# A change to a kernel

A Trainium2 kernel in Tile. Each change is traced through the code before it is run; then its result is given, and at the end why.

## The inputs

From the reference program:

~~~python
D_MODEL = 1024
BATCH = 1
SEQ = 1024
DEPTH = 1
NSA_HEADS = 8
NSA_KV_HEADS = 2
NSA_GROUP = NSA_HEADS // NSA_KV_HEADS
HEAD_DIM = 64
CMP_BLOCK = 32
CMP_STRIDE = 16
CMP_HIDDEN = 256
SEL_BLOCK = 64
SEL_TOPK = 8
WINDOW = 256
WIN_QBLOCK = 128
FORCE_SCORE = 1.0e4
RET_HEADS = 4
RET_QK_DIM = 64
RET_V_DIM = 128
RET_CHUNK = 128
D_FF = 4 * D_MODEL
ROPE_THETA = 10000.0
EPS = 1e-6
NEG_INF = -1.0e30
NSA_Q_DIM = NSA_HEADS * HEAD_DIM
NSA_KV_DIM = NSA_KV_HEADS * HEAD_DIM
NSA_GATE_DIM = 3 * NSA_HEADS
RET_QK_WIDTH = RET_HEADS * RET_QK_DIM
RET_V_WIDTH = RET_HEADS * RET_V_DIM
MIX_WIDTH = NSA_Q_DIM + RET_V_WIDTH
IN_SIZES = [NSA_Q_DIM, NSA_KV_DIM, NSA_KV_DIM, NSA_KV_DIM, NSA_KV_DIM, NSA_KV_DIM, NSA_KV_DIM,
            NSA_GATE_DIM, RET_QK_WIDTH, RET_QK_WIDTH, RET_V_WIDTH, RET_V_WIDTH]
IN_WIDTH = sum(IN_SIZES)
kernel_name = "hybrid_nsa_retention_sqrelu"
_drawn_inputs = setup_inputs
def setup_inputs(seed: int = 0) -> dict:
    key = jax.random.key(seed)
    ks = jax.random.split(key, 16)
    nrm = lambda k, shape, s: jax.random.normal(k, shape, jnp.float32) * s
    L = DEPTH
    return {
        "x": nrm(ks[0], (BATCH, SEQ, D_MODEL), 1.0),
        "ln1_w": 1.0 + nrm(ks[1], (L, D_MODEL), 0.02),
        "w_in": nrm(ks[2], (L, D_MODEL, IN_WIDTH), D_MODEL ** -0.5),
        "q_norm_w": 1.0 + nrm(ks[3], (L, HEAD_DIM), 0.02),
        "k_norm_w": 1.0 + nrm(ks[4], (L, 3, HEAD_DIM), 0.02),
        "cmp_pe_k": nrm(ks[5], (L, CMP_BLOCK, HEAD_DIM), 0.02),
        "cmp_pe_v": nrm(ks[6], (L, CMP_BLOCK, HEAD_DIM), 0.02),
        "cmp_wk1": nrm(ks[7], (L, CMP_BLOCK * HEAD_DIM, CMP_HIDDEN), (CMP_BLOCK * HEAD_DIM) ** -0.5),
        "cmp_wk2": nrm(ks[8], (L, CMP_HIDDEN, HEAD_DIM), CMP_HIDDEN ** -0.5),
        "cmp_wv1": nrm(ks[9], (L, CMP_BLOCK * HEAD_DIM, CMP_HIDDEN), (CMP_BLOCK * HEAD_DIM) ** -0.5),
        "cmp_wv2": nrm(ks[10], (L, CMP_HIDDEN, HEAD_DIM), CMP_HIDDEN ** -0.5),
        "ret_norm_w": 1.0 + nrm(ks[11], (L, RET_HEADS, RET_V_DIM), 0.02),
        "w_out": nrm(ks[12], (L, MIX_WIDTH, D_MODEL), MIX_WIDTH ** -0.5),
        "ln2_w": 1.0 + nrm(ks[13], (L, D_MODEL), 0.02),
        "w_up": nrm(ks[14], (L, D_MODEL, D_FF), D_MODEL ** -0.5),
        "w_down": nrm(ks[15], (L, D_FF, D_MODEL), D_FF ** -0.5),
    }
def setup_inputs(seed=0):
    import zlib
    import numpy as np
    out = dict(_drawn_inputs(seed))
    spreads = {}
    factors = {'ln1_w': 2.973,
     'q_norm_w': 8.0,
     'k_norm_w': 8.0,
     'cmp_pe_k': 26.662,
     'cmp_pe_v': 64.0,
     'ret_norm_w': 6.565,
     'ln2_w': 9.545}
    for name, (base, spread) in spreads.items():
        noise = np.random.default_rng([zlib.crc32(name.encode()), seed]).standard_normal(out[name].shape)
        drawn = base * np.exp(spread * noise) if base else spread * noise
        out[name] = __import__('jax').numpy.asarray(drawn.astype(out[name].dtype))
    for name, factor in factors.items():
        out[name] = (out[name] * factor).astype(out[name].dtype)
    return out
~~~

## The kernel

This version passes the check below. Parts that the changes do not touch are left out, as marked.

~~~python
import itertools
import math
from contextlib import ExitStack, nullcontext
import numpy as np
import concourse.bass as bass
import concourse.tile as tile
from concourse import mybir
from concourse._compat import with_exitstack
F32 = mybir.dt.float32
F32R = mybir.dt.float32r
I32 = mybir.dt.int32
AF = mybir.ActivationFunctionType
ALU = mybir.AluOpType
AX = mybir.AxisListType
PSUM = bass.MemoryType.PSUM
DRAM = bass.MemoryType.DRAM
S = 1024
D = 1024
NK = 8
NH = 8
NT = 8
FF = 4096
# ... lines 23 to 32 stand in the diff
RETW = 22
NVEC = 26
def weave(main, side, ratio):
    due = 0.0
    for _ in main:
        due += ratio
        while due >= 1.0:
            due -= 1.0
            if next(side, "end") == "end":
                due = -1e9
    for _ in side:
        pass
def blend(a, b, side, ratio):
    due = 0.0
    while True:
        x, y = next(a, "end"), next(b, "end")
        if x == "end" and y == "end":
            return
        due += ratio
        while due >= 1.0:
            due -= 1.0
            next(side, None)
def alternate(a, b):
    while True:
        x, y = next(a, "end"), next(b, "end")
        if x == "end" and y == "end":
            return
        yield
def staggered(gens):
    old = iter(())
    for g in gens:
        for step in g:
            yield
            if step == "tail":
                break
            next(old, None)
        yield from old
        old = g
    yield from old
def chain(*gens):
    for g in gens:
        yield from g
@with_exitstack
def hybrid_layer(ctx, tc, xT, x, wfm, wv, vecs, pe, w1, w2, w_out, w_up, w_down,
                 ident_d, bones_d, tabs, cmask_d, cau_d, win_d, tri_d, rowm_d, selc_d, out):
    nc = tc.nc
    dram = ctx.enter_context(tc.tile_pool(name="dram", bufs=1, space=DRAM))
    top = ctx.enter_context(tc.tile_pool(name="top", bufs=1))
    cst = ctx.enter_context(tc.tile_pool(name="cst", side="right", bufs=1))
    anchor = []
    def paced():
        return tc.issue_after(anchor[0]) if anchor else nullcontext()
    banks = ctx.enter_context(tc.tile_pool(name="banks", reuse_waits="tile", bufs=1, space=PSUM))
    class Ring:
        def widen(self):
            self.banks = itertools.cycle(BANKS["A2"] + BANKS["S2"][:2])
        def __init__(self, name):
            self.banks = itertools.cycle(BANKS[name])
        def tile(self, shape, dtype, name, tag=None):
            return banks.tile(shape, dtype, name=name, tag=f"bank{next(self.banks)}")
    def const(name, src, shape, pool):
        t = pool.tile(shape, F32, name=name)
        nc.gpsimd.dma_start(t, src)
        return t
    vec = top.tile([128, NVEC], F32, name="vec")
    nc.sync.dma_start(vec, vecs)
    ones = top.tile([128, 128], F32, name="ones")
    nc.vector.memset(ones, 1.0)
    dC = dram.tile([128, 2, 2, S + 64], F32R, name="dC")
    dK = dram.tile([128, 2, 2, S], F32R, name="dK")
    dQ = [dram.tile([128, 2, 2, S], F32R, name=f"dQ{g}") for g in range(2)]
    dRQ = dram.tile([128, 2, 2, S], F32R, name="dRQ")
    dRK = dram.tile([128, 2, 2, S], F32R, name="dRK")
# ... lines 106 to 111 stand in the diff
    nr1 = cst.tile([128, NT], F32, name="nr1")
    r1sq64 = cst.tile([128, NT], F32, name="r1sq64")
    gates = cst.tile([128, NT, 24], F32, name="gates")
    kcy = cst.tile([128, 2, 2, 64], F32R, name="kcy")
    vcs = [cst.tile([128, 2, 2, 64], F32R, name=f"vcs{g}") for g in range(2)]
    def head(d, h, part):
        return d[32 * h:32 * h + 32, part]
    def move(dst, src, q=None):
        return (q or nc.sync).dma_start(dst.bitcast(F32), src.bitcast(F32)).ins
    def fetch(tile, d, h, ts, swap=0):
        for part in range(2):
            at = 64 * (part ^ swap)
            move(tile[at:at + 64], head(d, h, part)[:, :, ts])
    def sub_lo(lo, src, hi, eng=nc.vector):
        eng.tensor_tensor(lo, src, hi.bitcast(F32), op=ALU.subtract)
    def rsqrt(pool, v, shape, tag):
        y = pool.tile(shape, F32, name=tag + "_y", tag=tag + "_y")
        a = pool.tile(shape, F32, name=tag + "_a", tag=tag + "_a")
        nc.vector.tensor_scalar(y.bitcast(I32), v.bitcast(I32), scalar1=-0.5, scalar2=1597463007.0,
                                op0=ALU.mult, op1=ALU.add)
        for n in range(3):
            nc.vector.tensor_tensor(a, y, y, op=ALU.mult)
            nc.vector.scalar_tensor_tensor(a, a, -0.5, v, op0=ALU.mult, op1=ALU.mult)
            nc.vector.scalar_tensor_tensor(v if n == 2 else y, a, 1.5, y, op0=ALU.add, op1=ALU.mult)
    st = ExitStack()
    xp = st.enter_context(tc.tile_pool(name="xp", reuse_waits="tile", bufs=1))
    wp = st.enter_context(tc.tile_pool(name="wp", reuse_waits="tile", bufs=WBUF))
    stage = ExitStack()
    sb = stage.enter_context(tc.tile_pool(name="sb", reuse_waits="tile", bufs=2))
    xhi = [xp.tile([128, S], F32R, name=f"xhi{k}") for k in range(NK)]
    xlo = [xp.tile([128, S], F32R, name=f"xlo{k}") for k in range(NK)]
    order = [("C", 0), ("C", 2), ("KW", 0), ("C", 1), ("C", 3), ("KW", 1), ("KW", 2), ("KW", 3)] + [
        (n, c) for n in ("V", "Q0", "Q1", "RQ", "RK", "RG0", "RVA", "RVB", "RG1") for c in range(4)]
    chunks = {}
    def ahead():
        if len(chunks) < len(order):
            key = order[len(chunks)]
            chunks[key] = load_chunk(*key)
    def load_chunk(name, c):
        shape = [128, 4, 128] if name in TAB else [128, 2, 280 if name == "V" else 256]
        n = shape[1] * shape[2]
        src = wv[c] if name == "V" else wfm[PIECES.index(name), c]
        raw = wp.tile([128, 560], F32, name=f"wr_{name}{c}", tag="wraw", bufs=RBUF)
        hi = wp.tile([128, 560], F32R, name=f"wh_{name}{c}", tag="whi")
        lo = wp.tile([128, 560], F32R, name=f"wl_{name}{c}", tag="wlo")
        nc.sync.dma_start(raw[:, :n], src)
        nc.scalar.copy(hi[:, :n], raw[:, :n])
        sub_lo(lo[:, :n], raw[:, :n], hi[:, :n], nc.vector if name in ("C", "KW") else nc.gpsimd)
        return [w[:, :n].rearrange("p (k c) -> p k c", k=shape[1]) for w in (hi, lo)]
    def prep_x(k):
        raw = xr.tile([128, S], F32, name=f"xraw{k}", tag="raw")
        for h in range(2):
            ts = slice(512 * h, 512 * h + 512)
            nc.sync.dma_start(raw[:, ts], xT[k][:, ts])
            nc.scalar.activation(xhi[k][:, ts], raw[:, ts], AF.Copy, scale=vec[:, k:k + 1])
            nc.vector.scalar_tensor_tensor(xlo[k][:, ts], raw[:, ts], vec[:, k:k + 1], xhi[k][:, ts].bitcast(F32),
                                           op0=ALU.mult, op1=ALU.subtract)
        return raw
    def add_squares(k, raw, acc):
        sq = acc if k == 0 else xr.tile([128, S], F32, name=f"xsq{k}", tag="xsq", bufs=2)
        nc.scalar.activation(sq, raw, AF.Square)
        if k:
            nc.vector.tensor_tensor(acc, acc, sq, op=ALU.add)
    def stats(acc):
        ssum = pms.tile([128, NT], F32, name="ssum", tag="pt")
        for t in range(NT):
            nc.tensor.matmul(ssum[:, t:t + 1], acc[:, 128 * t:128 * t + 128], ones[:, 0:1], start=True, stop=True)
        nc.vector.tensor_scalar(r1, ssum, scalar1=1.0 / D, scalar2=EPS, op0=ALU.mult, op1=ALU.add)
        rsqrt(cst, r1, [128, NT], "r1n")
        nc.vector.tensor_tensor(r1sq, r1, r1, op=ALU.mult)
        nc.vector.tensor_scalar(nr1, r1, scalar1=-1.0, scalar2=None, op0=ALU.mult)
        nc.vector.tensor_scalar(r1sq64, r1sq, scalar1=1.0 / 64, scalar2=None, op0=ALU.mult)
    def mm3(ps, name, t, k, half):
        wh, wl = (w[:, k % 4] for w in chunks[name, 2 * t + k // 4])
        ts = slice(half * 512, half * 512 + 512)
        nc.tensor.matmul(ps, wh, xhi[k][:, ts], start=k == 0, stop=False)
        nc.tensor.matmul(ps, wh, xlo[k][:, ts], start=False, stop=False)
        nc.tensor.matmul(ps, wl, xhi[k][:, ts], start=False, stop=k == NK - 1)
# ... lines 190 to 196 left out
    def drain_rope(name, half, pA, pB):
        t0 = half * 4
        ts = slice(half * 512, half * 512 + 512)
# ... lines 200 to 202 left out
        t2 = sb.tile([128, 512], F32, name=f"t2_{name}{half}", tag="t2", bufs=1)
        t3 = sb.tile([128, 512], F32, name=f"t3_{name}{half}", tag="t3")
        t4 = sb.tile([128, 512], F32, name=f"t4_{name}{half}", tag="t4", bufs=1)
        if name in WCOL:
            raw = sb.tile([128, 2, 512], F32, name=f"raw_{name}{half}", tag="raw")
            sq = sb.tile([128, 2, 512], F32, name=f"sq_{name}{half}", tag="sq", bufs=1)
            for j, p in ((0, pA), (1, pB)):
                nc.scalar.copy(raw[:, j], p)
                nc.scalar.activation(sq[:, j], p, AF.Square)
            ss = pms.tile([128, 4, 4], F32, name=f"ss_{name}{half}", tag="pt")
            nc.gpsimd.tensor_tensor(sq[:, 0], sq[:, 0], sq[:, 1], op=ALU.add)
            for t in range(4):
                nc.tensor.matmul(ss[:, t], sq[:, 0, t * 128:(t + 1) * 128], bones, start=True, stop=True)
            s = sb.tile([128, 4, 4], F32, name=f"s_{name}{half}", tag="s")
            nc.vector.tensor_tensor(s, ss, r1sq64[:, t0:t0 + 4, None].broadcast_to([128, 4, 4]),
                                    op=ALU.mult)
            nc.vector.tensor_scalar(s, s, scalar1=EPS, scalar2=None, op0=ALU.add)
            rsqrt(sb, s, [128, 4, 4], "sn")
            nc.vector.scalar_tensor_tensor(
                s, s, -0.125 if name[0] == "Q" else 1.0,
                r1[:, t0:t0 + 4, None].broadcast_to([128, 4, 4]), op0=ALU.mult, op1=ALU.mult)
# ... lines 224 to 231 left out
            wa, wb = vec[:, WCOL[name]:WCOL[name] + 1], vec[:, WCOL[name] + 1:WCOL[name] + 2]
            a, b = raw[:, 0], raw[:, 1]
            nc.vector.tensor_tensor(a, a, bc, op=ALU.mult)
            nc.vector.tensor_tensor(b, b, bc, op=ALU.mult)
            for o, u, w, tb in ((t1, a, wa, cos), (t2, b, wb, sin), (t3, b, wb, cos), (t4, a, wa, sin)):
                nc.vector.scalar_tensor_tensor(o, u, w, tb, op0=ALU.mult, op1=ALU.mult)
        else:
            for o, u, tb in ((t1, pA, cos), (t4, pA, sin), (t2, pB, sin), (t3, pB, cos)):
                nc.vector.tensor_tensor(o, u, tb, op=ALU.mult)
        nc.vector.tensor_tensor(t1, t1, t2, op=ALU.subtract)
        nc.vector.tensor_tensor(t3, t3, t4, op=ALU.add)
        dst = {"C": dC, "KW": dK, "Q0": dQ[0], "Q1": dQ[1], "RQ": dRQ, "RK": dRK}[name]
        for j, o in ((0, t1), (1, t3)):
            stg = sb.tile([128, 2, 512], F32R, name=f"stg_{name}{half}{j}", tag="stg", bufs=SB)
            nc.scalar.copy(stg[:, 0], o)
            sub_lo(stg[:, 1], o, stg[:, 0])
            move(dst[:, :, j, ts], stg, nc.gpsimd)
    def fm_piece(name, pp=None):
        load_tables(name)
        pp = pp or {}
        for t in range(2):
            for h in range(2):
                if (t, h) in pp:
                    continue
                p = pp[t, h] = pacc.tile([128, 512], F32, name=f"a_{name}{t}{h}", tag="acc")
                for k in range(NK):
# ... lines 258 to 260 left out
                    if k % 2:
                        yield
                if t:
                    drain_rope(name, h, pp[0, h], p)
                    yield
    def tm_piece(name):
        n = 280 if name == "V" else 256
        for t in range(NT):
            p = pacc.tile([128, 512], F32, name=f"a_{name}{t}", tag="acc")
            tk = slice(t * 128, t * 128 + 128)
            for k in range(NK):
                wh, wl = (c[:, k % 2, :n] for c in chunks[name, k // 2])
                with paced():
                    nc.tensor.matmul(p[:, :n], xhi[k][:, tk], wh, start=k == 0, stop=False)
                    nc.tensor.matmul(p[:, :n], xhi[k][:, tk], wl, start=False, stop=False)
                    nc.tensor.matmul(p[:, :n], xlo[k][:, tk], wh, start=False, stop=k == NK - 1)
                if k % 2 and t == 7:
                    ahead()
                if k % 2:
                    yield
# ... lines 281 to 307 left out
    def compress():
# ... lines 309 to 314 left out
        for j in range(2):
            for kv in range(2):
                dst, src = [w[:, kv, :, j] for w in (w2h, w2l)], w2r[:, kv]
                if kv == 0:
                    dst = [w.rearrange("p f (i j) -> p f i j", j=2) for w in dst]
                    src = src.rearrange("p f (j i) -> p f i j", j=2)
                nc.scalar.copy(dst[0], src)
                sub_lo(dst[1], src, dst[0])
        for kv in range(2):
            ext = cp.tile([128, 2, 2, S + 64], F32R, name=f"ext{kv}", tag="ext", bufs=1)
            for g in range(2):
                for hl in range(2):
                    src = head(dC, 2 * kv + g, hl)
# ... lines 328 to 330 left out
            for hf in range(2):
                ps = pcp.tile([128, 2, 2, 66], F32, name=f"cps{kv}{hf}", tag="pt")
                for i in range(16):
                    if i % 4 == 0:
                        raw = cp.tile([128, 4, 128], F32, name=f"w1r{kv}{hf}{i}", tag="w1r", bufs=3)
# ... lines 336 to 339 left out
                        wh = cp.tile([128, 4, 128], F32R, name=f"w1h{kv}{hf}{i}", tag="w1h", bufs=3)
                        wl = cp.tile([128, 4, 128], F32R, name=f"w1l{kv}{hf}{i}", tag="w1l", bufs=3)
# ... lines 342 to 348 left out
                lo = cp.tile([128, 2, 66], F32, name=f"clo{kv}{hf}", tag="clo")
# ... lines 350 to 383 left out
    def retention(h, hf):
        half = slice(512 * hf, 512 * hf + 512)
# ... lines 386 to 402 left out
        for i in range(2):
# ... lines 404 to 429 left out
            for e in range(2):
                if c:
                    nc.tensor.matmul(yc[:, e], rq[:, t0 + 128 * e:t0 + 128 * e + 128], sh, start=True, stop=False)
                for kt in range(e + 1):
                    cs = slice(256, 384) if kt else slice(128 * e, 128 * e + 128)
# ... lines 435 to 468 left out
        for _ in range(2):
# ... lines 470 to 480 left out
    with ExitStack() as s1:
        pacc = Ring("A1")
        pcp = Ring("C1")
        pms = Ring("M1")
        first = [("C", 0, 0), ("C", 1, 0), ("KW", 0, 0), ("C", 0, 1), ("C", 1, 1), ("KW", 0, 1)][:5]
        ps = {f: pacc.tile([128, 512], F32, name="a_%s%d%d" % f, tag="acc") for f in first}
        with tc.tile_pool(name="xr", side="right", reuse_waits="tile", bufs=XBUF) as xr:
            acc = xr.tile([128, S], F32, name="xacc", bufs=1)
            for k in range(NK):
                for _ in range({0: 1, 2: 3, 4: 2}.get(k, 0)):
                    ahead()
                raw = prep_x(k)
# ... lines 493 to 516 left out
        with tc.tile_pool(name="cp", reuse_waits="tile", bufs=2) as cp:
# ... lines 518 to 520 left out
        ak = late.enter_context(tc.tile_pool(name="ak", side="right", reuse_waits="tile", bufs=3))
        ae = late.enter_context(tc.tile_pool(name="ae", side="right", reuse_waits="tile", bufs=1))
        def load_k(g, half):
            out = []
            ts = slice(512 * half, 512 * half + 512)
# ... lines 526 to 547 left out
        for half in range(2):
            keys[0, half] = load_k(0, half)
        qs = {0: load_q(0, 3)}
        for half in range(2):
# ... lines 552 to 560 left out
    def attention(other):
# ... lines 562 to 613 left out
        def scores(g, J, r, q, res):
            h = 4 * g + r
            ks, kw = ([keys.get((g, half), (None, None))[br] for half in range(2)] for br in range(2))
            sm = ap.tile([128, 3, 2, 2], F32, name=f"rs{J}{h}", tag="rs", bufs=4)
            mn = ap.tile([128, 2, 3], F32, name=f"mn{J}{h}", tag="mn", bufs=4)
            for u in range(2):
# ... lines 620 to 624 left out
                for col in range(0, n, 512):
# ... lines 626 to 628 left out
                    if n <= 512:
                        parts = [(0, n, cau[:, 512 - n:512], False)]
                    else:
                        m = w if col + w < n else w - 128
                        blocks = biases[g, J][:, u, col // 64:(col + m) // 64]
                        parts = [(0, m, blocks, True)] if m else []
                        if m < w:
                            parts.append((m, 128, cau[:, 384:512], False))
                    for o, m, msk, rep in parts:
                        src, dst = ps[:, o:o + m], buf[:, col + o:col + o + m]
                        if rep:
                            msk = msk[:, :, None].broadcast_to([128, m // 64, 64])
                            src = src.rearrange("p (j k) -> p j k", k=64)
                            dst = dst.rearrange("p (j k) -> p j k", k=64)
                        nc.vector.tensor_tensor_reduce(
                            out=dst, in0=src, in1=msk, scale=1.0,
                            scalar=3.0e38 if step == 0 else mn[:, u, (step - 1) % 2:(step - 1) % 2 + 1],
                            op0=ALU.add, op1=ALU.min, accum_out=mn[:, u, step % 2:step % 2 + 1])
                        step += 1
                    yield
                fin = (step - 1) % 2
                nc.scalar.activation(buf[:, :n], buf[:, :n], AF.Exp, scale=-1.0,
# ... lines 651 to 654 left out
                nc.vector.tensor_tensor_reduce(
                    out=buf[:, 1024:1024 + m], in0=ps[:, :m], in1=winm[:, 384 - m:384], scale=1.0,
                    scalar=3.0e38, op0=ALU.add, op1=ALU.min, accum_out=mn[:, u, 2:3])
                nc.scalar.activation(buf[:, 1024:1024 + m], buf[:, 1024:1024 + m], AF.Exp, scale=-1.0,
                                     bias=mn[:, u, 2:3], accum_out=sm[:, 0, u, 1:2])
                res.append((buf, n, m))
                yield
            nc.vector.reciprocal(sm[:, 1], sm[:, 0])
            nc.vector.tensor_tensor(sm[:, 2], sm[:, 1], gates[:, 2 * J:2 * J + 2, 8 + h:24:8], op=ALU.mult)
            for u, (buf, n, m) in enumerate(res):
                nc.gpsimd.tensor_scalar(buf[:, :n], buf[:, :n], scalar1=sm[:, 2, u, 0:1], scalar2=1.0,
                                        op0=ALU.mult, op1=ALU.mult)
                nc.gpsimd.tensor_scalar(buf[:, 1024:1024 + m], buf[:, 1024:1024 + m],
                                        scalar1=sm[:, 2, u, 1:2], scalar2=1.0, op0=ALU.mult, op1=ALU.mult)
            yield
        def split_T(pt, w, nm):
            th = ap.tile([128, 512], F32R, name=f"th{nm}", tag="th", bufs=TBUF)
            tl = ap.tile([128, 512], F32R, name=f"tl{nm}", tag="tl", bufs=TBUF)
            nc.scalar.copy(th[:, :w], pt[:, :w])
            sub_lo(tl[:, :w], pt[:, :w], th[:, :w])
            return th, tl
        def cmp_T(g, J, rp_):
# ... lines 677 to 682 left out
            nc.scalar.copy(ch, pt[:, :256])
            sub_lo(cl, pt[:, :256], ch)
            return ch, cl
        box = {}
        def values(g, J, r, res):
# ... lines 688 to 691 left out
            for kt in range(2 * J + 2):
                us = [u for u in range(2) if kt <= 2 * J + u]
                work.append((kt, 0, us, [128 * kt] * len(us)))
            for kt in range(max(0, 2 * J - 2), 2 * J + 2):
                us = [u for u in range(2) if max(0, 2 * J + u - 2) <= kt <= 2 * J + u]
                work.append((kt, 1, us, [1024 + 128 * (kt - max(0, 2 * J + u - 2)) for u in us]))
            banks = [[]]
            used = 0
            for item in work:
                if used + 128 * len(item[2]) > 512:
                    banks.append([])
                    used = 0
                banks[-1].append((used, item))
# ... lines 705 to 707 left out
            def product():
                bank, parts, last = todo.pop(0)
                for n, (o, (kt, br, us, cols)) in enumerate(bank):
                    cs = slice(128 * us[0], 128 * us[-1] + 128)
                    end = last and n == len(bank) - 1
                    for q in parts:
                        mm = nc.tensor.matmul(po[:, cs], vals[g, kt // 4][:, kt % 4, br], q[:, o:o + 128 * len(us)],
                                              start=False, stop=end and q is parts[1])
                anchor[:] = [mm.ins]
            for i, bank in enumerate(banks):
                pt = ppt.tile([128, 512], F32, name=f"pt{J}{h}{i}", tag="pt")
                for o, (kt, br, us, cols) in bank:
                    for u, c in zip(us, cols):
                        nc.tensor.transpose(pt[:, o:o + 128], res[u][0][:, c:c + 128], ident)
                        o += 128
                todo.append((bank, split_T(pt, o, f"{J}{h}{i}"), i == len(banks) - 1))
# ... lines 724 to 726 left out
                elif len(todo) > 3:
                    product()
                yield
            while todo:
                product()
                yield
            finish(J, h, po)
            yield
        def finish(J, h, po):
            hp, e = divmod(h, 2)
            if e == 0:
                box["m"] = ap.tile([128, 256], F32, name=f"mh{J}{hp}", tag="mh", bufs=1)
                box["t"] = ap.tile([128, 256], F32, name=f"mt{J}{hp}", tag="mt", bufs=1)
            mh, tmp = box["m"], box["t"]
            sl = slice(64 * e, 64 * e + 64)
            nc.scalar.copy(tmp[sl], po[64:128])
            nc.vector.tensor_tensor(mh[sl], po[0:64], tmp[sl], op=ALU.add)
            if e:
                m2 = ap.tile([128, 2, 256], F32R, name=f"m2{J}{hp}", tag="m2", bufs=1)
                nc.scalar.copy(m2[:, 0], mh)
                sub_lo(m2[:, 1], mh, m2[:, 0], nc.gpsimd)
                move(dMix[hp][:, :, 256 * J:256 * J + 256], m2, nc.gpsimd)
                stored.add((hp, J))
        before = [iter(())] * 2
        for _ in compressed(0, 3, qs[0]):
            next(other, None)
        for i, (g, J) in enumerate(order_gj):
# ... lines 754 to 760 left out
            for r in range(4):
                res = []
                now = scores(g, J, r, qs[i], res)
                if r in (1, 2):
                    now = chain(now, itertools.islice(nxt, 4 if r == 1 else 9))
                blend(before.pop(0), now, other, RATE[i])
                before.append(values(g, J, r, res))
# ... lines 768 to 770 left out
        pacc.widen()
        for _ in other:
            pass
    stored, mixa, mixr, wo, hac, r2, totals = set(), {}, {}, {}, [], [], {}
    mxs = ExitStack()
    def load_wout(o, part, eng):
        raw = op.tile([128, 4, 128], F32, name=f"wor{o}{part}", tag="wor", bufs=WOR)
        nc.sync.dma_start(raw, w_out[o][:, 4 * part:4 * part + 4])
        wh = op.tile([128, 4, 128], F32R, name=f"woh{o}{part}", tag=f"woh{o}")
        wl = op.tile([128, 4, 128], F32R, name=f"wol{o}{part}", tag=f"wol{o}")
        nc.scalar.copy(wh, raw)
        sub_lo(wl, raw, wh, eng)
        wo[o, part] = wh, wl
    def load_mix(pool, hf):
        for k in range(4):
            m = mixa[k, hf] = pool.tile([128, 2, 512], F32R, name=f"mixa{k}{hf}", tag=f"m{k}")
            move(m, dMix[k][:, :, 512 * hf:512 * hf + 512])
    def product(p, o, part, mix, hf, ks=range(4)):
        wh, wl = wo[o, part]
        for k in ks:
            mh, ml = mix[k, hf][:, 0], mix[k, hf][:, 1]
            with paced():
                nc.tensor.matmul(p, wh[:, k], mh, start=k == ks[0], stop=False)
                nc.tensor.matmul(p, wh[:, k], ml, start=False, stop=False)
                nc.tensor.matmul(p, wl[:, k], mh, start=False, stop=k == ks[-1])
            yield
    def rows_a(hf):
        ts = slice(512 * hf, 512 * hf + 512)
        load_mix(mb if hf else ma, hf)
        for o in range(NK):
            p = pacc.tile([128, 512], F32, name=f"oa{o}{hf}", tag="acc")
            yield from product(p, o, 0, mixa, hf)
            nc.vector.tensor_tensor(hac[o][:, ts], p, hac[o][:, ts], op=ALU.add)
            yield
# ... lines 805 to 841 stand in the diff
        psc = Ring("S2")
        ppt = Ring("T2")
        pov = Ring("O2")
        attention(chain(*(piece(n) for n in ("RVA", "RVB", "RG1")), early()))
    late.close()
    mb = mxs.enter_context(tc.tile_pool(name="mb", reuse_waits="tile", bufs=1))
    with ExitStack() as s1:
        rp = s1.enter_context(tc.tile_pool(name="rp", side="right", reuse_waits="tile", bufs=RT))
        psc = Ring("S3")
        pacc = Ring("A3")
# ... lines 852 to 948 stand in the diff
    f = np.float32
    t = np.arange(S)
    inv = (10000.0 ** (-np.arange(32, dtype=np.float64) / 32)).astype(f)
    ang = t.astype(f)[:, None] * inv[None, :]
    cos, sin = np.cos(ang).T, np.sin(ang).T
    tabs = np.empty((4, 128, 2, S), f)
    tabs[1, :, 0], tabs[1, :, 1] = np.tile(cos, (4, 1)), np.tile(sin, (4, 1))
    tabs[0, :64] = tabs[1, :64]
    tabs[0, 64:, 0], tabs[0, 64:, 1] = 1.0, 0.0
    for h in range(4):
        lg = math.log(1.0 - 2.0 ** (-5.0 - h))
        gq, gk = np.exp(lg * (t + 1)), np.exp(-lg * (t + 1)) * 64 ** -0.5
        r = slice(32 * h, 32 * h + 32)
        tabs[2, r, 0], tabs[2, r, 1] = cos * gq, sin * gq
        tabs[3, r, 0], tabs[3, r, 1] = cos * gk, sin * gk
    tabs = tabs.reshape(4, 128, 2, 2, 512).transpose(0, 3, 1, 2, 4)
    bones = np.kron(np.eye(4), np.ones((32, 1)))
    p = np.arange(128)
    tok = (128 * np.arange(8)[None, :] + p[:, None])
    c = np.arange(64)
    cmask = np.where((16 * (c - 56) + 31)[None] <= p[:, None], 0.0, BIG)
    caus = np.where(p[None, :] <= p[:, None], 0.0, BIG)
    cau = np.concatenate([np.zeros((128, 384)), caus], 1)
    win = np.concatenate([np.where(p[None, :] > p[:, None], 0.0, BIG), np.zeros((128, 128)), caus], 1)
    tri = (p[:, None] <= p[None, :])
# ... lines 974 to 979 left out
    add = np.where(forced, 1e4, np.where(valid, 0.0, -1.0))
    selc = np.stack([mul, add], 2)
# ... lines 982 to 984 left out
def _layout(x, ln1_w, w_in, q_norm_w, k_norm_w, cmp_pe_k, cmp_pe_v, cmp_wk1, cmp_wk2, cmp_wv1, cmp_wv2,
            ret_norm_w, w_out, ln2_w, w_up, w_down):
# ... lines 987 to 989 left out
    lo, hi = np.arange(32), np.arange(32, 64)
    def pair(starts):
        return np.concatenate([s + lo for s in starts] + [s + hi for s in starts])
# ... lines 993 to 1004 left out
    one = np.ones(64, xs.dtype)
    qn, kn = a(q_norm_w)[0], a(k_norm_w)[0]
    vecs = [a(ln1_w)[0].reshape(8, 128).T, a(ln2_w)[0].reshape(8, 128).T]
    for heads in ([kn[0], kn[0], one, one], [kn[1], kn[1], kn[2], kn[2]], [qn] * 4):
        vecs.append(np.concatenate([h[:32] for h in heads])[:, None])
        vecs.append(np.concatenate([h[32:] for h in heads])[:, None])
    vecs.append(a(ret_norm_w)[0].T)
# ... lines 1012 to 1015 left out
    arrs = dict(
        xT=xs.T.reshape(8, 128, S), x=xs.reshape(8, 128, D), wfm=wfm, wv=wv,
        vecs=np.concatenate(vecs, 1), pe=np.tile(np.stack([a(cmp_pe_k)[0].T, a(cmp_pe_v)[0].T]), (1, 1, 2)),
        w1=w1, w2=w2, w_out=tiles(a(w_out)[0]), w_up=tiles(a(w_up)[0]),
        w_down=a(w_down)[0].reshape(32, 128, D))
    return {k: np.ascontiguousarray(v) for k, v in arrs.items()}
def kernel(**inputs):
# ... lines 1023 to 1027 left out
    for n in _NAMES:
        feed[f"in_{n}"] = arrs[n]
        args.append(nc.dram_tensor(f"in_{n}", arrs[n].shape, mybir.dt.from_np(arrs[n].dtype),
                                   kind="ExternalInput").ap())
    args.append(nc.dram_tensor("out_0", (8, 128, S), F32, kind="ExternalOutput").ap())
# ... lines 1033 to 1036 left out
    return np.ascontiguousarray(o.reshape(D, S).T)[None]
~~~

## The check

Each version is built for the chip and then run in the instruction-level simulator with its race detector on. The run must end, and the outputs must be finite and agree with the reference within bounds. A version can fail by a data race, a semaphore race, a deadlock, NaN or inf, wrong values, a read of memory that it has not written, or a refusal by the build. The simulator fills memory that was never written with NaN and refuses most reads of bytes that still belong to an earlier tile. Tile gives a tile its slot at its first write; tiles of one tag take their slots in the order in which the code first writes them, while other ready work may be reordered; a deadlock over slots is found when the kernel is built.

## Change 1, to the kernel above

~~~diff
--- before.py
+++ after.py
@@ -23,10 +23,10 @@
 EPS = 1e-6
 BIG = 1.0e30
 WBUF, RBUF, XBUF, VBUF, PBUF, TBUF = 6, 2, 6, 2, 5, 4
-SB, WOR, RL, RT, FR = 3, 2, 5, 3, 3
+SB, WOR, RL, RT = 3, 2, 5, 3
 CR, RR, RR2, RATE = 0.5, 0.7, 1.0, [0.85, 0.6, 0.45, 0.4, 0.5, 0.6, 0.55, 0.4, 1.0]
 BANKS = {"A1": [0, 1, 2, 3, 4], "M1": [5, 6], "C1": [7], "S2": [5, 6, 7], "T2": [0, 1, 2], "O2": [3], "A2": [4],
-         "S3": [5, 6], "M3": [0, 1, 2], "A3": [4, 7, 3], "A4": [4, 7, 3, 5, 6, 2], "R4": [0, 1], "U5": [0, 1, 2, 3], "D5": [4, 5, 6, 7]}
+         "S3": [5, 6], "M3": [0, 1, 2], "A3": [4, 7, 3], "A4": [4, 7, 3, 5, 6, 2], "R4": [0, 1], "UX": [0, 1, 2], "UY": [3, 4, 7], "UZ": [5, 6], "D8": [0, 1, 2, 3, 4, 5, 6, 7]}
 PIECES = ["C", "KW", "Q0", "Q1", "RQ", "RK", "RVA", "RVB", "RG0", "RG1"]
 TAB = {"C": 0, "KW": 1, "Q0": 1, "Q1": 1, "RQ": 2, "RK": 3}
 WCOL = {"C": 16, "KW": 18, "Q0": 20, "Q1": 20}
@@ -106,6 +106,8 @@
     dRV = [dram.tile([NT, 128, 2, 2, 128], F32R, name=f"dRV{j}") for j in range(2)]
     dRG = [dram.tile([NT, 128, 2, 128], F32, name=f"dRG{j}") for j in range(2)]
     dV = dram.tile([NT, 128, 4, 2, 64], F32R, name="dV")
+    dH = [dram.tile([128, S], F32, name=f"dH{o}") for o in range(NK)]
+    dU = [dram.tile([128, S], F32, name=f"dU{f}") for f in range(32)]
     dMix = [dram.tile([128, 2, S], F32R, name=f"dMix{j}") for j in range(4)]
     r1 = cst.tile([128, NT], F32, name="r1")
     r1sq = cst.tile([128, NT], F32, name="r1sq")
@@ -805,37 +807,31 @@
             if hf:
                 load_wout(o, 1, nc.gpsimd)
             yield
-    def rows_r(hf, ks=range(4), then=None):
+    def rows_r(hf, ks=range(4), then=None, order=range(NK)):
         ts = slice(512 * hf, 512 * hf + 512)
-        for o in range(NK):
+        for o in order:
             p = pacc.tile([128, 512], F32, name=f"ob{o}{hf}{ks[0]}", tag="acc")
             yield from product(p, o, 1, mixr, hf, ks)
             nc.vector.tensor_tensor(hac[o][:, ts], p, hac[o][:, ts], op=ALU.add)
             if then:
                 then(o, hf)
             yield
-    def squares(pool, o, hf):
-        h = hac[o][:, 512 * hf:512 * hf + 512]
-        sq = r2[hf] if o == 0 else pool.tile([128, 512], F32, name=f"osq{o}{hf}", tag="osq", bufs=2)
-        nc.scalar.activation(sq, h, AF.Square)
-        if o:
-            nc.vector.tensor_tensor(r2[hf], r2[hf], sq, op=ALU.add)
     def early():
-        nonlocal op, ma
+        nonlocal op, ma, hs
         st.close()
         hs = ctx.enter_context(tc.tile_pool(name="hs", reuse_waits="tile", bufs=1))
         r2.extend(hs.tile([128, 512], F32, name=f"r2{hf}") for hf in range(2))
+        ma = ctx.enter_context(tc.tile_pool(name="ma", reuse_waits="tile", bufs=1))
         op = mxs.enter_context(tc.tile_pool(name="op", reuse_waits="tile", bufs=1))
-        ma = mxs.enter_context(tc.tile_pool(name="ma", reuse_waits="tile", bufs=1))
         for o in range(NK):
-            hac.append(hs.tile([128, S], F32, name=f"hac{o}"))
+            hac.append(hs.tile([128, S], F32, name=f"hac{o}", tag=f"hac{o}"))
             nc.sync.dma_start(hac[o], xT[o])
             load_wout(o, 0, nc.gpsimd)
             yield
         while not all((k, J) in stored for k in range(4) for J in range(2)):
             yield
         yield from rows_a(0)
-    op = ma = mb = None
+    op = ma = mb = hs = None
     with ExitStack() as s1:
         ap = s1.enter_context(tc.tile_pool(name="at", side="right", reuse_waits="tile", bufs=2))
         pacc = Ring("A2")
@@ -852,97 +848,224 @@
         pms = Ring("M3")
         weave(staggered(retention(h, 0) for h in range(4)), rows_a(1), RR)
         weave(staggered(retention(h, 1) for h in range(4)), chain(rows_r(0), rows_r(1, range(1))), RR2)
-    hp_ = ctx.enter_context(tc.tile_pool(name="hp", side="right", reuse_waits="tile", bufs=1))
-    hhi = [hp_.tile([128, S], F32R, name=f"hhi{k}") for k in range(NK)]
-    hlo = [hp_.tile([128, S], F32R, name=f"hlo{k}") for k in range(NK)]
-    fw = ctx.enter_context(tc.tile_pool(name="fw", side="right", reuse_waits="tile", bufs=2))
-    def split_w(pool, src, nm, bufs):
-        raw = fw.tile([128, 1024], F32, name=f"fr_{nm}", tag="fraw", bufs=FR)
-        nc.sync.dma_start(raw, src)
-        hi = pool.tile([128, 1024], F32R, name=f"fh_{nm}", tag="fh" + nm[0], bufs=bufs)
-        lo = pool.tile([128, 1024], F32R, name=f"fl_{nm}", tag="fl" + nm[0], bufs=bufs)
-        nc.scalar.copy(hi, raw)
-        sub_lo(lo, raw, hi)
-        return hi, lo
-    wu = {}
+    NU, NG, CH = 16, 8, 4
+    ups = ExitStack()
+    hp_ = ups.enter_context(tc.tile_pool(name="hp", side="right", reuse_waits="tile", bufs=1))
+    fw = ups.enter_context(tc.tile_pool(name="fw", side="right", reuse_waits="tile", bufs=1))
+    hhi = {n: [hp_.tile([128, 512], F32R, name=f"bh{n}{m}") for m in range(4)] for n in ("11", "21", "T2")}
+    hlo = {"T2": [hp_.tile([128, 512], F32R, name=f"blT2{m}") for m in range(4)]}
+    mas = [ma.tile([128, 2, 512], F32R, name=f"bl{k}", tag=f"m{k}") for k in range(4)]
+    for i, n in enumerate(("11", "21")):
+        hlo[n] = [t[:, i] for t in mas]
+    def split(to, raw):
+        nc.scalar.copy(to[0], raw)
+        sub_lo(to[1], raw, to[0])
+    def minus(out, a, b, op=ALU.subtract):
+        nc.vector.tensor_tensor(out, a, b, op=op)
+    def quarter(half, m, hf):
+        return hac[4 * half + m][:, 512 * hf:512 * hf + 512]
+    def small(nm):
+        return fw.tile([128, 512], F32, name=nm, tag="wt", bufs=8)
+    def scaled(o, hf):
+        ts = slice(512 * hf, 512 * hf + 512)
+        nc.gpsimd.dma_start(dH[o][:, ts], hac[o][:, ts])
+        nc.scalar.activation(hac[o][:, ts], hac[o][:, ts], AF.Copy, scale=vec[:, 8 + o:9 + o])
+    def part(n, m):
+        return hhi[n][m], hlo[n][m]
+    def early_sums(m):
+        t2 = small(f"T2{m}")
+        minus(quarter(0, m, 0), quarter(0, m, 1), quarter(0, m, 0))
+        minus(t2, quarter(1, m, 1), quarter(0, m, 0))
+        split(part("T2", m), t2)
+        minus(quarter(1, m, 0), quarter(1, m, 0), t2)
+    def late_sums():
+        for m in range(4):
+            split(part("T1", m), quarter(0, m, 0))
+        for m in range(4):
+            minus(quarter(0, m, 1), quarter(1, m, 1), quarter(0, m, 1))
+            split(part("T3", m), quarter(0, m, 1))
+        for m in range(4):
+            split(part("22", m), quarter(1, m, 1))
+        for m in range(4):
+            split(part("T4", m), quarter(1, m, 0))
+    slots = itertools.chain([8, 9, 10, 11, 8, 9, 10, 11], itertools.cycle(range(12)))
+    def operand(p, n):
+        i = next(slots)
+        pool, tag = (hs, f"hac{i}") if i < 8 else (fw, f"wo{i}")
+        t = pool.tile([128, 2, 512], F32R, name=f"w{n}_{p}", tag=tag)
+        return t[:, 0], t[:, 1]
+    wu, wr = {}, {}
+    def fetch_up(p):
+        if p < NU:
+            wr[p] = [small(f"wr{p}{i}") for i in range(4)]
+            for i, t in enumerate(wr[p]):
+                nc.sync.dma_start(t, w_up[2 * p + i // 2][:, 4 * (i % 2):4 * (i % 2) + 4].rearrange("p k c -> p (k c)"))
+    def first_up(p):
+        wu[p] = {}
+        for i, n in enumerate(("11", "12")):
+            wu[p][n] = operand(p, n)
+            split(wu[p][n], wr[p][i])
+    def rest_up(p):
+        a1, a2, b1, b2 = wr.pop(p)
+        s1, s2, s3, s4 = (small(f"s{p}{i}") for i in range(4))
+        minus(s1, b1, b2, ALU.add)
+        minus(s2, s1, a1)
+        minus(s3, a1, b1)
+        minus(s4, a2, s2)
+        for n, t in (("S2", s2), ("S1", s1), ("S3", s3), ("S4", s4), ("22", b2)):
+            wu[p][n] = operand(p, n)
+            split(wu[p][n], t)
+    px, py_, pz = Ring("UX"), Ring("UY"), Ring("UZ")
+    def up(p):
+        w = wu[p]
+        def product(ps, wn, hn, first):
+            wh, wl = w[wn]
+            for m in range(4):
+                cs = slice(128 * m, 128 * m + 128)
+                bh, bl = part(hn, m)
+                nc.tensor.matmul(ps, wh[:, cs], bh, start=first and m == 0, stop=False)
+                nc.tensor.matmul(ps, wh[:, cs], bl, start=False, stop=False)
+                nc.tensor.matmul(ps, wl[:, cs], bh, start=False, stop=m == 3)
+        def temp(nm):
+            return fp.tile([128, 512], F32, name=f"{nm}{p}", tag="tmp", bufs=6)
+        def relu2(src, i, hf):
+            u = temp(f"u{i}{hf}")
+            nc.scalar.activation(u, src, AF.Relu)
+            nc.scalar.activation(u, u, AF.Square)
+            nc.gpsimd.dma_start(dU[2 * p + i][:, 512 * hf:512 * hf + 512], u)
+        x = px.tile([128, 512], F32, name=f"px{p}")
+        z = pz.tile([128, 512], F32, name=f"pz{p}")
+        product(x, "11", "11", True)
+        s1 = temp("s1")
+        nc.scalar.copy(s1, x)
+        product(z, "12", "21", True)
+        nc.vector.tensor_tensor(s1, z, s1, op=ALU.add)
+        relu2(s1, 0, 0)
+        yield
+        y = py_.tile([128, 512], F32, name=f"py{p}")
+        product(x, "S2", "T2", False)
+        s2 = temp("s2")
+        nc.scalar.copy(s2, x)
+        product(y, "S1", "T1", True)
+        s5 = temp("s5")
+        nc.scalar.copy(s5, y)
+        yield
+        product(x, "S3", "T3", False)
+        nc.vector.tensor_tensor(s5, x, s5, op=ALU.add)
+        relu2(s5, 1, 1)
+        product(y, "S4", "22", False)
+        nc.vector.tensor_tensor(s2, y, s2, op=ALU.add)
+        relu2(s2, 0, 1)
+        yield
+        product(x, "22", "T4", False)
+        relu2(x, 1, 0)
+        yield
+    fetch_up(0)
+    for o in range(NK):
+        scaled(o, 0)
+        split(part("21" if o >= 4 else "11", o % 4), quarter(o // 4, o % 4, 0))
+    first_up(0)
+    pacc = Ring("A4")
+    def ready(o, hf):
+        scaled(o, 1)
+        if o >= 4:
+            early_sums(o - 4)
+    for _ in rows_r(1, range(1, 4), ready, (0, 4, 1, 5, 2, 6, 3, 7)):
+        pass
+    mxs.close()
+    fp = ctx.enter_context(tc.tile_pool(name="fp", reuse_waits="tile", bufs=2))
+    hq = ups.enter_context(tc.tile_pool(name="hq", side="right", reuse_waits="tile", bufs=1))
+    for n in ("T1", "T3", "22", "T4"):
+        hhi[n] = [hq.tile([128, 512], F32R, name=f"bh{n}{m}") for m in range(4)]
+        hlo[n] = [hq.tile([128, 512], F32R, name=f"bl{n}{m}") for m in range(4)]
+    v2 = {}
+    def scale(hf):
+        for o in range(NK):
+            h = fp.tile([128, 512], F32, name=f"hs{o}{hf}", tag="tmp", bufs=6)
+            nc.sync.dma_start(h, dH[o][:, 512 * hf:512 * hf + 512])
+            if o == 0:
+                nc.scalar.activation(r2[hf], h, AF.Square)
+            else:
+                nc.scalar.activation(h, h, AF.Square)
+                nc.vector.tensor_tensor(r2[hf], r2[hf], h, op=ALU.add)
+        ps = pz.tile([128, 512], F32, name=f"pr{hf}")
+        nc.tensor.matmul(ps, ones, r2[hf], start=True, stop=True)
+        v2[hf] = fp.tile([128, 512], F32, name=f"rv2{hf}", bufs=1)
+        nc.vector.tensor_scalar(v2[hf], ps, scalar1=1.0 / D, scalar2=EPS, op0=ALU.mult, op1=ALU.add)
+        nc.vector.reciprocal(r2[hf], v2[hf])
+    fetch_up(1)
+    first_up(1)
+    first = [up(0), up(1)]
+    for u in first:
+        next(u)
+    rest_up(0)
+    late_sums()
+    rest_up(1)
+    fetch_up(2)
+    for _ in first[0]:
+        pass
+    first_up(2)
+    fetch_up(3)
+    for _ in first[1]:
+        pass
+    for p in range(2, NU):
+        rest_up(p)
+        if p + 1 < NU:
+            first_up(p + 1)
+        fetch_up(p + 2)
+        for _ in up(p):
+            pass
+        if p in (6, 8):
+            scale(p // 2 - 3)
+    ups.close()
     with ExitStack() as s1:
-        pacc = Ring("A4")
-        def parts(o, hf):
+        fd = s1.enter_context(tc.tile_pool(name="fd", reuse_waits="tile", bufs=1))
+        pd = Ring("D8")
+        places = [[(fd, f"d{g}{i}") for i in range(12 + 4 * g)] + [(ma, f"m{k}") for k in range(4 - 4 * g)] for g in range(2)]
+        def load_down(g):
+            ops = []
+            for n, f in enumerate(range(CH * g, CH * g + CH)):
+                for i, (nm, src) in enumerate((("u", dU[f]), ("w", w_down[f]))):
+                    raw = fd.tile([128, S], F32, name=f"d{nm}r{f}", tag="raw", bufs=4)
+                    nc.sync.dma_start(raw, src)
+                    to = []
+                    for j in range(2):
+                        pool, tag = places[(g + 1) % 2][4 * n + 2 * i + j]
+                        to.append(pool.tile([128, S], F32R, name=f"d{nm}{j}{f}", tag=tag))
+                    split(to, raw)
+                    ops.append(to)
+            return ops[0::2], ops[1::2]
+        def down(ps, o, hf, us, ws, i):
+            cs, ts = slice(128 * o, 128 * o + 128), slice(512 * hf, 512 * hf + 512)
+            (uh, ul), (wh, wl) = us[i], ws[i]
+            nc.tensor.matmul(ps, wh[:, cs], uh[:, ts], start=i == 0, stop=False)
+            nc.tensor.matmul(ps, wl[:, cs], uh[:, ts], start=False, stop=False)
+            nc.tensor.matmul(ps, wh[:, cs], ul[:, ts], start=False, stop=i == CH - 1)
+        def add(ps, g, o, hf):
             ts = slice(512 * hf, 512 * hf + 512)
-            h = hac[o][:, ts]
-            nc.scalar.activation(hhi[o][:, ts], h, AF.Copy, scale=vec[:, 8 + o:9 + o])
-            nc.vector.scalar_tensor_tensor(hlo[o][:, ts], h, vec[:, 8 + o:9 + o],
-                                           hhi[o][:, ts].bitcast(F32), op0=ALU.mult, op1=ALU.subtract)
-        for f in range(2):
-            wu[f] = split_w(fw, w_up[f].rearrange("p k c -> p (k c)"), f"u{f}", 2)
+            y = ys[o][:, ts]
+            if g == 0:
+                nc.vector.tensor_tensor(y, y, v2[hf], op=ALU.mult)
+            nc.vector.tensor_tensor(y, ps, y, op=ALU.add)
+            if g == NG - 1:
+                (nc.vector if o == NK - 1 else nc.gpsimd).tensor_tensor(y, y, r2[hf], op=ALU.mult)
+                nc.sync.dma_start(out[o][:, ts], y)
+        ops = {0: load_down(0)}
+        ys = [hs.tile([128, S], F32, name=f"y{o}", tag=f"hac{o}") for o in range(NK)]
         for o in range(NK):
-            parts(o, 0)
-        for _ in rows_r(1, range(1, 4), parts):
-            pass
-    mxs.close()
-    NC_, CH = 16, 2
-    with ExitStack() as st:
-        fp = st.enter_context(tc.tile_pool(name="fp", reuse_waits="tile", bufs=2))
-        pu = Ring("U5")
-        pd = Ring("D5")
-        def load_up(f):
-            if f < 2 * NC_:
-                wu[f] = split_w(fw, w_up[f].rearrange("p k c -> p (k c)"), f"u{f}", 2)
-        def up(f):
-            wh, wl = wu.pop(f)
-            uh = fp.tile([128, S], F32R, name=f"uh{f}", tag="uh", bufs=4)
-            ul = fp.tile([128, S], F32R, name=f"ul{f}", tag="ul", bufs=4)
-            for hf in range(2):
-                ts = slice(512 * hf, 512 * hf + 512)
-                ps = pu.tile([128, 512], F32, name=f"pu{f}{hf}", tag="u")
-                for k in range(NK):
-                    cs = slice(128 * k, 128 * k + 128)
-                    nc.tensor.matmul(ps, wh[:, cs], hhi[k][:, ts], start=k == 0, stop=False)
-                    nc.tensor.matmul(ps, wh[:, cs], hlo[k][:, ts], start=False, stop=False)
-                    nc.tensor.matmul(ps, wl[:, cs], hhi[k][:, ts], start=False, stop=k == NK - 1)
-                u = fp.tile([128, 512], F32, name=f"u{f}{hf}", tag="u", bufs=3)
-                nc.scalar.activation(u, ps, AF.Relu)
-                nc.scalar.activation(u, u, AF.Square)
-                nc.scalar.copy(uh[:, ts], u)
-                sub_lo(ul[:, ts], u, uh[:, ts])
-            load_up(f + 2)
-            return uh, ul
-        def down(c, us, ws):
-            for o in range(NK):
-                cs = slice(128 * o, 128 * o + 128)
-                for hf in range(2):
-                    ts = slice(512 * hf, 512 * hf + 512)
-                    ps = pd.tile([128, 512], F32, name=f"pd{c}{o}{hf}", tag="d")
-                    for i in range(CH):
-                        (uh, ul), (wh, wl) = us[i], ws[i]
-                        nc.tensor.matmul(ps, wh[:, cs], uh[:, ts], start=i == 0, stop=False)
-                        nc.tensor.matmul(ps, wl[:, cs], uh[:, ts], start=False, stop=False)
-                        nc.tensor.matmul(ps, wh[:, cs], ul[:, ts], start=False, stop=i == CH - 1)
-                    y = hac[o][:, ts]
-                    if c == 0:
-                        nc.vector.tensor_tensor(y, y, v2[hf], op=ALU.mult)
-                    nc.vector.tensor_tensor(y, ps, y, op=ALU.add)
-                    if c == 1 and o == NK - 1:
-                        nc.vector.reciprocal(r2[hf], v2[hf])
-                    if c == NC_ - 1:
-                        (nc.vector if o == NK - 1 else nc.gpsimd).tensor_tensor(y, y, r2[hf], op=ALU.mult)
-                        nc.sync.dma_start(out[o][:, ts], y)
-        def scale(hf):
-            for o in range(NK):
-                squares(fp, o, hf)
-            ps = pd.tile([128, 512], F32, name=f"pr{hf}", tag="d")
-            nc.tensor.matmul(ps, ones, r2[hf], start=True, stop=True)
-            v2[hf] = fp.tile([128, 512], F32, name=f"rv2{hf}", bufs=1)
-            nc.vector.tensor_scalar(v2[hf], ps, scalar1=1.0 / D, scalar2=EPS, op0=ALU.mult, op1=ALU.add)
-        us, v2 = {}, {}
-        for c in range(NC_):
-            for f in range(2 * c, 2 * c + 3):
-                if f < 2 * NC_ and f not in us:
-                    us[f] = up(f)
-                    if f < 2:
-                        scale(f)
-            ws = [split_w(fp, w_down[f], f"d{f}", 3) for f in (2 * c, 2 * c + 1)]
-            down(c, [us[2 * c], us[2 * c + 1]], ws)
+            nc.sync.dma_start(ys[o], dH[o])
+        for g in range(NG):
+            if g < NG - 1:
+                ops[g + 1] = load_down(g + 1)
+            us, ws = ops.pop(g)
+            units = list(itertools.product(range(NK), range(2)))
+            for some in ([units[:8], units[8:]] if g == 0 else [[u] for u in units]):
+                ps = {u: pd.tile([128, 512], F32, name=f"pd{g}{u[0]}{u[1]}") for u in some}
+                for i in range(CH):
+                    for u in some:
+                        down(ps[u], *u, us, ws, i)
+                for u in some:
+                    add(ps[u], g, *u)
 _NAMES = ["xT", "x", "wfm", "wv", "vecs", "pe", "w1", "w2", "w_out", "w_up", "w_down",
           "ident", "bones", "tabs", "cmask", "cau", "winm", "tri", "rowm", "selc"]
 def _constants():
~~~

### Trace

1. The diff in order.
 - Constants: `FR` is dropped; the rings U5 and D5 become UX (banks 0-2), UY (3, 4, 7), UZ (5, 6) and D8 (0-7).
 - DRAM: `dH` (8 tiles) and `dU` (32 tiles) are added.
 - `rows_r` gains `order`; `squares` goes; `early` makes `hs` nonlocal, moves `ma` to `ctx` and tags hac tiles `hac{o}`.
 - The up phase becomes a seven-product scheme on 2x2 blocks, with pools `hp`, `fw`, `hq`, `fp`, tags `wt` (bufs=8) and `wo8`-`wo11`, and reuse of the `hac0`-`hac7` slots.
 - The down phase becomes 8 groups of 4 with pool `fd`, the `ma` slots, and `ys` in the hac slots.

2. Algebra of `up`. `wr[p]` gives a1, a2 (tile 2p, k halves) and b1, b2 (tile 2p+1). S1=b1+b2, S2=S1-a1, S3=a1-b1, S4=a2-S2. `early_sums` turns B11 into T1=B12-B11, makes T2=B22-T1, and turns B21 into B21-T2; `late_sums` makes T3=B22-B12. x holds P1, then P1+P6, then plus P7, then plus b2·(B21-T2), which is C21. z+s1 is C11; s5+x is C22 before the last addition; y=P5+P3 plus s2 is C12. The four `relu2` targets (0,0), (1,1), (0,1), (1,0) match, so the values are right.

3. Does `product(x, "S2", "T2", False)` add rather than overwrite? The first product has `start=first and m == 0` over all 512 columns and 128 partitions, which sets the bits. The Trainium skill's PSUM page says that a matmul without the first flag adds where the bit is set, and that engine reads do not change bits. Ring UX gives x a bank that y and z do not share, so no other start clears those bits. As far as these bits go, the additions hold.

4. Order of hac updates. `rows_r(1, range(1, 4), ready, (0, 4, 1, 5, ...))` runs `ready(0,1)`, then `ready(4,1)`, which calls `early_sums(0)`. Both halves of hac[0] and hac[4] are scaled by then, since `scaled(o, 0)` ran for every o. The splits of "11" and "21" read the hf=0 quarters before that. `scaled` copies the unscaled value to `dH` first, and that copy's read precedes the scaling write in the trace, so Tile has a write-after-read dependence to enforce.

5. The `wo`/`hac` slots. `slots` gives first_up(0): 8, 9; first_up(1): 10, 11; rest_up(0): S2 8, S1 9, S3 10, S4 11, and "22" takes `hac0`. Is that a cycle, given that `late_sums` reads hac[0] after `rest_up(0)` in the code? The `late_sums` readers need only hac and fresh `hq` tiles, not "22" of p=0; being ready work they may be placed ahead of the "22" write. For later p, the slot taken by first_up(p+1) was last held by an S operand of p-1, already consumed by `up(p-1)`. This tag alone makes no deadlock.

6. The `wt` slots: `return fw.tile([128, 512], F32, name=nm, tag="wt", bufs=8)`. First writes in code order:
 - `fetch_up(0)`: wr00, wr01, wr02, wr03, by DMA (4 slots);
 - `early_sums(0..3)`: T20-T23 (4 slots, 8 in use);
 - `fetch_up(1)`: wr10-wr13, which need four releases;
 - `rest_up(0)`: s01, s02, s03, s04.
 T2m is last read by `minus(quarter(1, m, 0), quarter(1, m, 0), t2)`, so those four are released and wr1 takes their slots. In use afterwards: wr0 (4) and wr1 (4), all 8.

7. Can s01, written by `minus(s1, b1, b2, ALU.add)`, get a slot? Each holder's last reader:
 - wr00 (a1): `minus(s2, s1, a1)` and `minus(s3, a1, b1)`, where s2 needs s1;
 - wr01 (a2): `minus(s4, a2, s2)`, after s2;
 - wr02 (b1): `minus(s1, b1, b2, ALU.add)` itself, and s3;
 - wr03 (b2): s1 itself, and the "22" split;
 - wr10-wr13: a1, b1, a2, b2 are read in `rest_up(1)`. `first_up(1)` reads only indices 0 and 1, and both are read again there. Those reads involve s11-s14, which share the tag and come after s01-s04; wr13's reader `minus(s1, b1, b2, ALU.add)` writes s11 itself.
 So no wr0 tile can be released before s01 is written, and no wr1 tile before s11, which must follow s01 in the tag's order. s01 needs a ninth slot.

8. Could reordering escape it? wr1's DMAs could be held back, but the first writes of one tag go in code order, and `fetch_up(1)` stands before `rest_up(0)`. wr1 therefore takes its slots before s01 asks for one. Reuse of a slot inside a tile is ruled out too, because s1 is a whole new tile, not written in place over b1 or b2. The T2 tiles are the only ones among the first twelve that can be released, so 12 - 4 = 8 are held whatever the DMA timing.

9. A middle trip shows the same shape. Before `rest_up(2)`, `fetch_up(2)` and `fetch_up(3)` have both been issued; wr2 and wr3 hold 8 slots and s21 needs another. At the end, p=15, `fetch_up(16)` does nothing, so only wr15 is held and the four s tiles fit; that trip is never reached.

10. Remaining places.
 - Space in the up phase: hp 32, fw 16+16, hq 64, fp 12+4, hs 4+32, ma 16 KiB, 196 KiB in all, that is 200,704 bytes. The usable space is about 208 KiB, leaving about 12,100 bytes for `top` and `cst`. Part of `cst` is left out, so that total cannot be closed; no refusal can be shown.
 - Down phase: `places[0]` has 12 + 4 entries and `places[1]` 16 + 0, and the index `4 * n + 2 * i + j` reaches 15, so it stays in range. fd is 28·4 + 16 = 128 KiB.
 - At g=0, eight units use eight banks, and each group starts with `i == 0`. `dH` and `dU` are fully written, in both halves, before they are loaded.
 - Operands: `tensor_tensor(s1, z, s1)`, `(s5, x, s5)` and `(s2, y, s2)` each take one PSUM input, and the gpsimd operations use SBUF only.

11. Weighing. The algebra, PSUM bits and hac reuse hold. A space overflow is possible but rests on unseen lines. The `wt` cycle is certain on every schedule that keeps the order within a tag: s01 waits for a slot whose release waits for s01. The forecast is that scheduling finds a deadlock over slots when the kernel is built.

Verdict before the run: it deadlocks (chance of passing: 5 in 100).

### Result

The version deadlocked.

~~~text
DeadlockException: Deadlock detected!
Tile s00_8716 (needed by I-8720, InstTensorTensor from kernel.py::864) is waiting for a slot of tag 'wt' of pool 'fw' (bufs=8); all of that tag's slots are held by wr00_8422, wr01_8423, wr02_8424, wr03_8425, wr10_8636, wr11_8637, wr12_8638, wr13_8639.
If the tiles on a line above must be live at the same time, raise bufs= for their tag or give some of them another tag.
  line 1156, in kernel: with tile.TileContext(nc, schedule_with_timeline_sim=True) as tc:
~~~

## Why change 1 failed

Another version passed the same check. Against the failing version (the hunks that bear on the fault; 2 others are left out):

~~~diff
--- before.py
+++ after.py
@@ -865,7 +865,7 @@
     def quarter(half, m, hf):
         return hac[4 * half + m][:, 512 * hf:512 * hf + 512]
     def small(nm):
-        return fw.tile([128, 512], F32, name=nm, tag="wt", bufs=8)
+        return fw.tile([128, 512], F32, name=nm, tag="w" + nm[0], bufs=4)
     def scaled(o, hf):
         ts = slice(512 * hf, 512 * hf + 512)
         nc.gpsimd.dma_start(dH[o][:, ts], hac[o][:, ts])
@@ -873,7 +873,7 @@
     def part(n, m):
         return hhi[n][m], hlo[n][m]
     def early_sums(m):
-        t2 = small(f"T2{m}")
+        t2 = op.tile([128, 512], F32, name=f"t2{m}", tag="t2", bufs=2)
         minus(quarter(0, m, 0), quarter(0, m, 1), quarter(0, m, 0))
         minus(t2, quarter(1, m, 1), quarter(0, m, 0))
         split(part("T2", m), t2)
@@ -897,7 +901,7 @@
     wu, wr = {}, {}
     def fetch_up(p):
         if p < NU:
-            wr[p] = [small(f"wr{p}{i}") for i in range(4)]
+            wr[p] = [small(f"raw{p}{i}") for i in range(4)]
             for i, t in enumerate(wr[p]):
                 nc.sync.dma_start(t, w_up[2 * p + i // 2][:, 4 * (i % 2):4 * (i % 2) + 4].rearrange("p k c -> p (k c)"))
     def first_up(p):
@@ -905,16 +909,19 @@
         for i, n in enumerate(("11", "12")):
             wu[p][n] = operand(p, n)
             split(wu[p][n], wr[p][i])
-    def rest_up(p):
-        a1, a2, b1, b2 = wr.pop(p)
+    def sums_up(p):
+        a1, a2, b1, b2 = wr[p]
         s1, s2, s3, s4 = (small(f"s{p}{i}") for i in range(4))
         minus(s1, b1, b2, ALU.add)
         minus(s2, s1, a1)
         minus(s3, a1, b1)
         minus(s4, a2, s2)
-        for n, t in (("S2", s2), ("S1", s1), ("S3", s3), ("S4", s4), ("22", b2)):
+        wr[p] = s2, s1, s3, s4, b2
+    def rest_up(p):
+        for n, t in zip(("S2", "S1", "S3", "S4", "22"), wr.pop(p)):
             wu[p][n] = operand(p, n)
             split(wu[p][n], t)
+            yield
     px, py_, pz = Ring("UX"), Ring("UY"), Ring("UZ")
     def up(p):
         w = wu[p]
@@ -965,6 +972,7 @@
         scaled(o, 0)
         split(part("21" if o >= 4 else "11", o % 4), quarter(o // 4, o % 4, 0))
     first_up(0)
+    sums_up(0)
     pacc = Ring("A4")
     def ready(o, hf):
         scaled(o, 1)
@@ -998,21 +1006,24 @@
     first = [up(0), up(1)]
     for u in first:
         next(u)
-    rest_up(0)
-    late_sums()
-    rest_up(1)
+    for _ in alternate(rest_up(0), late_sums()):
+        pass
+    sums_up(1)
+    for _ in rest_up(1):
+        pass
     fetch_up(2)
     for _ in first[0]:
         pass
     first_up(2)
-    fetch_up(3)
     for _ in first[1]:
         pass
     for p in range(2, NU):
-        rest_up(p)
+        sums_up(p)
+        for _ in rest_up(p):
+            pass
         if p + 1 < NU:
+            fetch_up(p + 1)
             first_up(p + 1)
-        fetch_up(p + 2)
         for _ in up(p):
             pass
         if p in (6, 8):
~~~

`small` puts every raw weight tile, every T2 tile and every s tile under one tag: `tag="wt", bufs=8`.

The first writes come in code order: `fetch_up(0)` four, `early_sums` four, `fetch_up(1)` four, then s00-s03 in `rest_up(0)`. The T2 tiles can be released, since nothing after `early_sums` reads them, and wr10-wr13 take their slots. Four plus four fill all eight.

s00 is the ninth. Its writer, `minus(s1, b1, b2, ALU.add)`, reads wr02 and wr03. wr00 and wr01 are also needed by `minus(s2, s1, a1)` and `minus(s4, a2, s2)`, which follow s00. wr10-wr13 are read in `rest_up(1)`, whose s tiles come after s00 in the tag. No holder can leave before s00 is written. The message names these eight holders.

The repair's `tag="w" + nm[0], bufs=4`, with the rename to `raw{p}{i}`, gives raw tiles and s tiles four slots each, and `t2` moves to pool `op`. Sums no longer compete with raw tiles. This cures the cycle. The deciding rule, that tiles of one tag take slots in order of first write, comes from the check's description, and the message confirms the block.

On a chip. The build stops while the instructions are being ordered, so no program exists and nothing reaches a chip.

The trace in hindsight. The forecast was right. Steps 6 to 8 decided it: four wr0, four T2 released, four wr1, so eight held and s01 (s00 in the message) waiting; the message lists the same eight tiles. One label is off: steps 6 to 9 number the s tiles from 1, while `small(f"s{p}{i}")` counts from 0, so the code's names are s00-s03; the argument does not change. Recounted: the `wo`/`hac` slots repeat as step 5 says (seven per p, twelve slots), 196 KiB in the up phase, 128 KiB for `fd`, and index 15 as the highest.

Step 5's finding that the hac slots make no cycle leans on reordering by the scheduler; the message names only `wt`, so that doubt stays open. The space total in step 10 rests on left-out lines of `cst`. Step 9's later trips, the PSUM accumulation of step 3 and the down phase were not run in this version.

To carry over. When helper tiles of several lifetimes share one tag, list their first writes in code order with each tile's last reader, and check that a new tile's slot can be freed without waiting for that tile's own writer or later ones, especially where prefetch runs ahead of the sums that consume it.
